# A change to a kernel

A Trainium2 kernel in Tile. Each change is traced through the code before it is run; then its result is given, and at the end why.

## The inputs

From the reference program:

~~~python
D_MODEL = 1024
BATCH = 1
SEQ = 2048
DEPTH = 1
CHUNK = 64
Q_BLOCK = 128
MEM_LEN = 256
EPS = 1e-6
MLA_HEADS = 4
MLA_Q_RANK = 256
MLA_KV_RANK = 128
MLA_NOPE = 64
MLA_ROPE = 32
MLA_V = 128
ROPE_THETA = 10000.0
FOX_HEADS = 4
FOX_DIM = 64
CHK_HEADS = 4
CHK_DIM = 64
CHK_LEFT = 8
BAND = (CHK_LEFT + 1) * CHUNK
REL_MAX = 128
REL_SIZE = (CHUNK - 1) + REL_MAX + 1
A_WIDTH = MLA_HEADS * MLA_V
B_WIDTH = FOX_HEADS * FOX_DIM
C_WIDTH = CHK_HEADS * CHK_DIM
MIX_WIDTH = A_WIDTH + B_WIDTH + C_WIDTH
IN_SIZES = (MLA_Q_RANK, MLA_KV_RANK, MLA_ROPE,
            B_WIDTH, B_WIDTH, B_WIDTH, FOX_HEADS,
            C_WIDTH, C_WIDTH, C_WIDTH)
IN_WIDTH = sum(IN_SIZES)
IN_SPLIT_POINTS = tuple(int(v) for v in np.cumsum(IN_SIZES)[:-1])
CROSS_HEADS = 4
CROSS_DIM = 128
CROSS_WIDTH = CROSS_HEADS * CROSS_DIM
FFN_HIDDEN = ((-(-(8 * D_MODEL) // 3) + 255) // 256) * 256
kernel_name = 'hybrid_mla_fox_chunkrel_block'
_drawn_inputs = setup_inputs
def setup_inputs(seed: int = 0) -> dict:
    key = jax.random.key(seed)
    ks = jax.random.split(key, 24)
    def nrm(k, shape, fan_in):
        return jax.random.normal(k, shape, jnp.float32) * (fan_in ** -0.5)
    def gain(k, shape):
        return 1.0 + 0.05 * jax.random.normal(k, shape, jnp.float32)
    L = DEPTH
    return {
        'x': jax.random.normal(ks[0], (BATCH, SEQ, D_MODEL), jnp.float32),
        'mem': jax.random.normal(ks[1], (BATCH, MEM_LEN, D_MODEL), jnp.float32),
        'norm_mix': gain(ks[2], (L, D_MODEL)),
        'w_in': nrm(ks[3], (L, D_MODEL, IN_WIDTH), D_MODEL),
        'q_norm': gain(ks[4], (L, MLA_Q_RANK)),
        'w_uq': nrm(ks[5], (L, MLA_Q_RANK, MLA_HEADS * (MLA_NOPE + MLA_ROPE)), MLA_Q_RANK),
        'kv_norm': gain(ks[6], (L, MLA_KV_RANK)),
        'w_ukv': nrm(ks[7], (L, MLA_KV_RANK, MLA_HEADS * (MLA_NOPE + MLA_V)), MLA_KV_RANK),
        'f_bias': jax.random.uniform(ks[8], (L, FOX_HEADS), jnp.float32, minval=1.0, maxval=4.0),
        'rel_bias': 0.3 * jax.random.normal(ks[9], (L, CHK_HEADS, REL_SIZE), jnp.float32),
        'out_norm': gain(ks[10], (L, MIX_WIDTH)),
        'w_o': nrm(ks[11], (L, MIX_WIDTH, D_MODEL), MIX_WIDTH),
        'norm_cross': gain(ks[12], (L, D_MODEL)),
        'norm_mem': gain(ks[13], (L, D_MODEL)),
        'w_cq': nrm(ks[14], (L, D_MODEL, CROSS_WIDTH), D_MODEL),
        'w_ckv': nrm(ks[15], (L, D_MODEL, 2 * CROSS_WIDTH), D_MODEL),
        'w_co': nrm(ks[16], (L, CROSS_WIDTH, D_MODEL), CROSS_WIDTH),
        'norm_ffn': gain(ks[17], (L, D_MODEL)),
        'w_gu': nrm(ks[18], (L, D_MODEL, 2 * FFN_HIDDEN), D_MODEL),
        'w_down': nrm(ks[19], (L, FFN_HIDDEN, D_MODEL), FFN_HIDDEN),
        'final_norm': gain(ks[20], (D_MODEL,)),
    }
def setup_inputs(seed=0):
    import zlib
    import numpy as np
    out = dict(_drawn_inputs(seed))
    spreads = {}
    factors = {'norm_cross': 8.0, 'norm_mem': 8.0, 'norm_ffn': 8.0}
    for name, (base, spread) in spreads.items():
        noise = np.random.default_rng([zlib.crc32(name.encode()), seed]).standard_normal(out[name].shape)
        drawn = base * np.exp(spread * noise) if base else spread * noise
        out[name] = jnp.asarray(drawn.astype(out[name].dtype))
    for name, factor in factors.items():
        out[name] = (out[name] * factor).astype(out[name].dtype)
    return out
~~~

## The kernel

This version passes the check below. Parts that the changes do not touch are left out, as marked.

~~~python
from contextlib import ExitStack
import concourse.bass as bass
import concourse.tile as tile
from concourse import mybir
from concourse.masks import make_identity
from concourse._compat import with_exitstack
F32 = mybir.dt.float32
F32R = mybir.dt.float32r
BF16 = mybir.dt.bfloat16
AF = mybir.ActivationFunctionType
ALU = mybir.AluOpType
PSUM = bass.MemoryType.PSUM
P = 128
S = 2048
D = 1024
KT = D // P
MEM = 256
EPS = 1e-6
NCH = 4
CH = 512
HALF = 1024
FF = 2816
NF = FF // P
BIG = 1.0e30
MLA_SCALE = 96.0 ** -0.5
CROSS_SCALE = 128.0 ** -0.5
@with_exitstack
def kernel_body(ctx: ExitStack, tc: tile.TileContext, a: dict, out: bass.AP, dbg=None):
    nc = tc.nc
    dbg = dbg or {}
    def f32(ap):
        return ap.bitcast(F32)
    def pool(es, name, **k):
        return es.enter_context(tc.tile_pool(name=name, bufs=1, reuse_waits="tile", **k))
    def scratch(shape, name):
        if name in dbg:
            return dbg[name]
        return tc.dram_tile(shape, F32, name=name)
    s_mqn = [[scratch([2, P, CH], f"s_mqn{m}_{c}") for c in range(NCH)] for m in range(2)]
    s_mqr = [scratch([2, P, CH], f"s_mqr{c}") for c in range(NCH)]
    s_mk = [[scratch([2, P, CH], f"s_mk{m}_{c}") for c in range(NCH)] for m in range(2)]
    s_kpe = [scratch([2, 32, CH], f"s_kpe{c}") for c in range(NCH)]
    s_mv = [scratch([2, CH, 512], f"s_mv{c}") for c in range(NCH)]
    s_qk = [[scratch([2, P, CH], f"s_qk{m}_{c}") for c in range(NCH)] for m in range(8)]
    s_fcv = [scratch([CH, 8, P], f"s_fcv{c}") for c in range(NCH)]
    s_cum = scratch([2, 2, 4, 16, P], "s_cum")
    s_ck = scratch([2, P, 4, MEM], "s_ck")
    s_cv = scratch([2, P, 2, 512], "s_cv")
    s_y = [scratch([CH, D], f"s_y{c}") for c in range(NCH)]
    s_x2 = [scratch([CH, D], f"s_x2_{c}") for c in range(NCH)]
# ... lines 51 to 57 stand in the diff
    ident = const.tile([P, P], F32, name="ident")
    make_identity(nc, ident)
    mask_d = const.tile([P, CH], F32, name="mask_d")
    nc.gpsimd.memset(mask_d, 0.0)
    nc.gpsimd.affine_select(out=mask_d[:, CH - P:CH], in_=mask_d[:, CH - P:CH], pattern=[[-1, P]],
                            compare_op=ALU.is_ge, fill=BIG, base=0, channel_multiplier=1)
    gains = const.tile([P, 48], F32, name="gains")
    G_MIX, G_OUT, G_CROSS, G_MEM, G_Q, G_KV = 0, 8, 16, 24, 32, 34
    lf = const.tile([P, 16, 4], F32, name="lf")
    s_mask = scratch([8, CH], "s_mask")
    nc.scalar.dma_start(gains[:, 0:35], a["gains"])
    def mm3(ps, pairs, start=True, stop=True):
        seq = []
        for (lh, ll), (rh, rl) in pairs:
            seq += [(lh, rh), (lh, rl), (ll, rh)]
        n = len(seq)
        for i, (l, r) in enumerate(seq):
            nc.tensor.matmul(ps, l, r, start=start and i == 0, stop=stop and i == n - 1)
    epsc = const.tile([P, 1], F32, name="epsc")
    nc.vector.memset(epsc, EPS)
    def rms_newton(ss, sizes):
        n = len(sizes)
        rs = sp.tile([P, 4], F32, name="rms_rs", tag="rms_rs", bufs=4)
        nt = sp.tile([P, 4], F32, name="rms_nt", tag="rms_nt", bufs=4)
        runs = [(0, n)] if len(set(sizes)) == 1 else [(i, i + 1) for i in range(n)]
        for i, j in runs:
            nc.scalar.activation(rs[:, i:j], ss[:, i:j], AF.Ln, bias=epsc, scale=1.0 / sizes[i])
            nc.vector.tensor_scalar(out=nt[:, i:j], in0=ss[:, i:j], scalar1=-0.5 / sizes[i], scalar2=-0.5 * EPS,
                                    op0=ALU.mult, op1=ALU.add)
        nc.scalar.activation(rs[:, 0:n], rs[:, 0:n], AF.Exp, scale=-0.5)
        nc.vector.tensor_mul(nt[:, 0:n], nt[:, 0:n], rs[:, 0:n])
        nc.vector.tensor_mul(nt[:, 0:n], nt[:, 0:n], rs[:, 0:n])
        nc.vector.tensor_scalar(out=nt[:, 0:n], in0=nt[:, 0:n], scalar1=1.5, scalar2=None, op0=ALU.add)
        return rs, nt
    def rms_scale(src, segs, junk, small):
        ss = small.tile([P, 4], F32, name="rms_ss", tag="rms_ss", bufs=4)
        for i, (lo, hi) in enumerate(segs):
            nc.scalar.activation(junk[:, lo:hi], src[:, lo:hi], AF.Square, accum_out=ss[:, i:i + 1])
        return rms_newton(ss, [hi - lo for lo, hi in segs])
    def rms_rows(src, segs, dst, small, junk=None):
        rs, nt = rms_scale(src, segs, dst if junk is None else junk, small)
        for i, (lo, hi) in enumerate(segs):
            nc.vector.tensor_scalar(out=dst[:, lo:hi], in0=src[:, lo:hi], scalar1=rs[:, i:i + 1],
                                    scalar2=nt[:, i:i + 1], op0=ALU.mult, op1=ALU.mult)
    def transpose_split(hts, goff, hpool, ppool, tag, bufs, ptag="tp", pbufs=2):
# ... lines 103 to 106 left out
    def transpose_steps(hts, goff, hpool, ppool, tag, bufs, ptag="tp", pbufs=2):
        hs, ls = [], []
        n = len(hts) * P
        def one(kt):
            ps = ppool.tile([P, CH], F32, name="tr_ps", tag=ptag, bufs=pbufs)
            for t, ht in enumerate(hts):
# ... lines 113 to 116 left out
            nc.scalar.mul(th, ps[:, 0:n], g)
            nc.vector.scalar_tensor_tensor(out=tl, in0=ps[:, 0:n], scalar=g, in1=f32(th),
                                           op0=ALU.mult, op1=ALU.subtract)
            hs.append(th)
            ls.append(tl)
        return [lambda kt=kt: one(kt) for kt in range(KT)], (hs, ls)
    def split(raw, hi, lo):
        nc.vector.tensor_copy(hi, raw)
        nc.gpsimd.tensor_sub(lo, raw, f32(hi))
    def split_ps(ps, hi, lo):
        nc.scalar.copy(hi, ps)
        nc.vector.tensor_sub(lo, ps, f32(hi))
    with ExitStack() as es:
        xp = pool(es, "p1x")
        op = pool(es, "p1o")
        hp = pool(es, "p1h")
        wp = pool(es, "p1w")
        stp = pool(es, "p1st")
        pp = pool(es, "p1p", space=PSUM)
        BLK = [420, 512, 512, 512]
        def load_wk(b, k, home=None):
            if home:
                wh, wl = home
            else:
                wh = wp.tile([P, 512], F32R, name=f"wh{b}", tag="wh", bufs=11)
                wl = wp.tile([P, 512], F32R, name=f"wl{b}", tag="wl", bufs=11)
            wr = wp.tile([P, 512], F32, name=f"wr{b}", tag="wr", bufs=4)
# ... lines 144 to 147 left out
            nc.vector.tensor_copy(wh[:, 0:o], wr[:, 0:o])
            eng = nc.gpsimd if k % 2 else nc.vector
            eng.tensor_sub(wl[:, 0:o], wr[:, 0:o], f32(wh[:, 0:o]))
            return wh, wl
        def load_block(b):
            return [load_wk(b, k) for k in range(KT)]
        def load_x(c, src=None, n=CH, goff=G_MIX):
            hs, ls = [], []
            def one(k):
                r = xp.tile([P, CH], F32, name="xr", tag="xr", bufs=3)
                nc.sync.dma_start(r[:, 0:n], (a["xT"] if src is None else src)[k * P:(k + 1) * P, c * CH:c * CH + n])
# ... lines 159 to 161 left out
                nc.scalar.mul(th, r[:, 0:n], g)
                nc.vector.scalar_tensor_tensor(out=tl, in0=r[:, 0:n], scalar=g, in1=f32(th), op0=ALU.mult,
                                               op1=ALU.subtract)
                hs.append(th)
                ls.append(tl)
            return [lambda k=k: one(k) for k in range(KT)], (hs, ls)
        rcol = [sp.tile([P, 4], F32, name=f"rcol{i}") for i in range(5)]
# ... lines 169 to 171 left out
        def stats(c, src=None, n=4):
            ss = sp.tile([P, 4], F32, name="ss", tag="rms_ss", bufs=4)
            for t in range(n):
                ht = xp.tile([P, D], F32, name="ht", tag="ht", bufs=2)
                r0 = c * CH + t * P if src is None else t * P
                nc.sync.dma_start(ht, (a["x"][0] if src is None else src)[r0:r0 + P, :])
                nc.scalar.activation(ht, ht, AF.Square, accum_out=ss[:, t:t + 1])
            rs, nt = rms_newton(ss, [D] * n)
            nc.vector.tensor_mul(rcol[c][:, 0:n], rs[:, 0:n], nt[:, 0:n])
            dg[c] = op.tile([P, 4, P], F32, name="dg", tag="dg", bufs=1)
            for t in range(n):
                nc.vector.tensor_scalar(out=dg[c][:, t, :], in0=ident, scalar1=rcol[c][:, t:t + 1], scalar2=None,
                                        op0=ALU.mult)
        def spread_rows(c, n=4):
            ps = pp.tile([P, CH], F32, name="rb", tag="tp", bufs=2)
# ... lines 187 to 189 left out
            nc.scalar.copy(rb[:, 0:n * P], ps[:, 0:n * P])
            return rb
        def mla_weights():
            r1 = xp.tile([P, 2, 4, P], F32, name="r1", tag="ht", bufs=2)
# ... lines 194 to 197 left out
            r2 = xp.tile([P, 768], F32, name="r2", tag="ht", bufs=2)
# ... lines 199 to 210 left out
        def round_masks():
            mr = xp.tile([8, 2, CH], F32, name="mr", tag="ht", bufs=2)
# ... lines 213 to 218 left out
        def store2(dst, sh, sl, rows=P, eng=None):
            for i, x in enumerate((sh, sl)):
                (eng or nc.sync).dma_start(dst[i], f32(x[0:rows, :]))
        def block0(c, hT, w):
            hh, hl = hT
# ... lines 224 to 226 left out
            def pair(k, t):
                ts = slice(t * P, (t + 1) * P)
                return (hh[k][:, ts], hl[k][:, ts]), (w[k][0][:, 0:n], w[k][1][:, 0:n])
            def tile_(t):
                ps = pp.tile([P, CH], F32, name="mm", tag="mm", bufs=3)
                mm3(ps[:, 0:n], [pair(k, t) for k in range(KT)])
                finish(t, ps)
            def first():
                ps = [pp.tile([P, CH], F32, name="mm", tag="mm", bufs=3) for _ in range(3)]
                ps.append(pp.tile([P, CH], F32, name="m2", tag="m2", bufs=3))
                for k in range(KT):
                    for t in range(4):
                        mm3(ps[t][:, 0:n], [pair(k, t)], start=k == 0, stop=k == KT - 1)
                for t in range(4):
                    finish(t, ps[t])
            def finish(t, ps):
                ck = op.tile([P, 420], F32, name="ck", tag="ck", bufs=2)
                nc.scalar.mul(ck, ps[:, 0:n], rcol[c][:, t:t + 1])
                cq = op.tile([P, 384], F32, name="cq", tag="cq", bufs=4)
                rms_rows(ck, [(0, 256), (256, 384)], cq, sp)
                nc.gpsimd.tensor_copy(kr[:, t, :], ck[:, 384:416])
                nc.gpsimd.tensor_copy(lf[:, c * 4 + t, :], ck[:, 416:420])
                cn.append(cq)
            return ([lambda t=t: tile_(t) for t in range(4)] if c else [first]), (kr, cn)
        def mla(c, kr, cn, mw):
# ... lines 252 to 258 left out
            def rope_k():
                t1 = op.tile([P, 4, 16], F32, name="t1", tag="t1", bufs=2)
                t2 = op.tile([P, 4, 16], F32, name="t2", tag="t2", bufs=2)
                x1, x2 = kr[:, :, 0:16], kr[:, :, 16:32]
                nc.gpsimd.tensor_mul(t1, x1, cosk)
                nc.gpsimd.tensor_mul(t2, x2, sink)
                nc.gpsimd.tensor_sub(kp[:, :, 0:16], t1, t2)
                t3 = op.tile([P, 4, 16], F32, name="t3", tag="t1", bufs=2)
                t4 = op.tile([P, 4, 16], F32, name="t4", tag="t2", bufs=2)
                nc.gpsimd.tensor_mul(t3, x1, sink)
                nc.gpsimd.tensor_mul(t4, x2, cosk)
                nc.gpsimd.tensor_add(kp[:, :, 16:32], t3, t4)
            def turn_c(j):
                ps = pp.tile([P, CH], F32, name="cTp", tag="tp", bufs=2)
# ... lines 273 to 277 left out
                nc.scalar.mul(th, ps, g)
                nc.vector.scalar_tensor_tensor(out=tl, in0=ps, scalar=g, in1=f32(th), op0=ALU.mult, op1=ALU.subtract)
                cT.append((th, tl))
            def turn_k():
                ps = pp.tile([P, CH], F32, name="kpT", tag="tp", bufs=2)
# ... lines 283 to 287 left out
            def queries(m):
                ps = pp.tile([P, CH], F32, name="m2", tag="m2", bufs=3)
                mm3(ps, [((uqh[:, k, m, :], uql[:, k, m, :]), cT[k]) for k in range(2)])
# ... lines 291 to 294 left out
            def rope_q():
                for m in range(2):
                    ps = pp.tile([P, CH], F32, name="m2", tag="m2", bufs=3)
                    mm3(ps, [((uqh[:, k, 2 + m, :], uql[:, k, 2 + m, :]), cT[k]) for k in range(2)])
                    r = op.tile([P, CH], F32, name="r", tag=f"r{m}", bufs=1)
                    nc.vector.tensor_mul(r, ps, tab[:, m, :])
                    rr.append(r)
                nc.vector.tensor_add(rr[0], rr[0], rr[1])
            def rope_q2():
                sh, sl = stage("st")
                nc.scalar.copy(sh, rr[0])
                nc.gpsimd.tensor_sub(sl, rr[0], f32(sh))
                store2(s_mqr[c], sh, sl)
            def keys(m):
                ps = pp.tile([P, CH], F32, name="m2", tag="m2", bufs=3)
                mm3(ps, [((ukh[:, m * P:(m + 1) * P], ukl[:, m * P:(m + 1) * P]), cT[2])])
# ... lines 311 to 313 left out
            def vals(t):
                ts = slice(t * P, (t + 1) * P)
                ps = pp.tile([P, CH], F32, name="m2", tag="m2", bufs=3)
                mm3(ps, [((cT[2][0][:, ts], cT[2][1][:, ts]), (ukh[:, 256:768], ukl[:, 256:768]))])
# ... lines 318 to 324 left out
        def block1(c, hT, w, t):
            hh, hl = hT
            ts = slice(t * P, (t + 1) * P)
            ps = pp.tile([P, CH], F32, name="mm", tag="mm", bufs=3)
            mm3(ps, [((hh[k][:, ts], hl[k][:, ts]), w[k]) for k in range(KT)])
# ... lines 330 to 332 left out
            nc.scalar.mul(sv[:, :, 0:64], psv, rc)
            nc.vector.scalar_tensor_tensor(out=sv[:, :, 64:128], in0=psv, scalar=rc, in1=f32(sv[:, :, 0:64]),
                                           op0=ALU.mult, op1=ALU.subtract)
            nc.sync.dma_start(s_fcv[c][t * P:(t + 1) * P, :, :], f32(sv))
        kept = []
        def keep(*store):
            kept.append(store)
            if len(kept) > 1:
                store2(*kept.pop(0), eng=nc.scalar)
        def block23(b, c, hT, w, last=False):
            hh, hl = hT
            def tile_(m):
                ms = slice(m * P, (m + 1) * P)
                ps = pp.tile([P, CH], F32, name="mm", tag="mm", bufs=3)
                mm3(ps, [((w[k][0][:, ms], w[k][1][:, ms]), (hh[k], hl[k])) for k in range(KT)])
                sh, sl = stage("st")
                r = stp.tile([P, CH], F32, name="r", tag="rq", bufs=1)
                nc.vector.scalar_tensor_tensor(out=r, in0=ps, scalar=-0.125 if m < 2 else 1.0, in1=rb[c], op0=ALU.mult,
                                               op1=ALU.mult)
                nc.scalar.copy(sh, r)
                nc.gpsimd.tensor_sub(sl, r, f32(sh))
                (keep if last else store2)(s_qk[(b - 2) * 4 + m][c], sh, sl)
            return [lambda m=m: tile_(m) for m in range(4)]
        def forget():
            fp = op
            fb = fp.tile([P, 4], F32, name="fb")
            nc.scalar.dma_start(fb, a["f_bias"].partition_broadcast(P).rearrange("p o f -> p (o f)"))
# ... lines 360 to 363 left out
            nc.vector.tensor_scalar(out=u, in0=z, scalar1=-1.0, scalar2=None, op0=ALU.mult)
            nc.vector.tensor_tensor(out=v, in0=z, in1=u, op=ALU.min)
            nc.scalar.activation(e, v, AF.Exp)
            nc.vector.tensor_scalar(out=u, in0=e, scalar1=1.0, scalar2=None, op0=ALU.add)
            nc.vector.tensor_scalar(out=v, in0=u, scalar1=-1.0, scalar2=None, op0=ALU.add)
            nc.vector.tensor_sub(v, e, v)
            nc.scalar.activation(e, u, AF.Ln)
            nc.vector.reciprocal(u, u)
# ... lines 372 to 380 left out
            p1 = pp.tile([P, CH], F32, name="fg1", tag="m2", bufs=3)
            nc.tensor.matmul(p1[:, 0:64], tri, zf, start=True, stop=True)
            p2 = pp.tile([P, CH], F32, name="fg2", tag="m2", bufs=3)
# ... lines 384 to 418 left out
        for half in range(2):
# ... lines 420 to 450 left out
        hh, hl = hm
        rm = spread_rows(4, 2)
        for t in range(2):
            ts = slice(t * P, (t + 1) * P)
# ... lines 455 to 472 left out
    with ExitStack() as es:
# ... lines 474 to 478 left out
        pp = pool(es, "app", space=PSUM)
# ... lines 480 to 539 left out
        BT = {}
# ... lines 541 to 549 left out
        def scores(u):
# ... lines 551 to 556 left out
            def plan(t):
# ... lines 558 to 563 left out
                def piece(done, n, first):
# ... lines 565 to 574 left out
                    while b < n:
# ... lines 576 to 580 left out
                        dst = ps[:, b * P:(b + run) * P]
                        if kind == "M":
                            rows = 100 if c == g else 96
                            seq = [(u.qa[0:rows, qs], kk[0][0:rows, ks]), (u.qa[0:96, qs], kk[1][0:96, ks]),
                                   (u.qb[0:96, qs], kk[0][0:96, ks])]
                        else:
                            seq = [(u.qa[:, qs], kk[0][:, ks]), (u.qb[:, qs], kk[1][:, ks])]
# ... lines 588 to 591 left out
                    dst = v.pt[:, done * P:done * P + w]
# ... lines 593 to 599 left out
                    else:
                        b0 = (k0 - (i - 4) + done) * P
                        add = mask_d[:, CH - w:CH] if kind == "F" else BT[h][:, b0:b0 + w]
# ... lines 603 to 606 left out
                def exp():
                    nc.scalar.activation(v.pt[:, 0:nk * P], v.pt[:, 0:nk * P], AF.Exp, bias=v.prev, scale=-1.0,
                                         accum_out=u.l[:, t:t + 1])
# ... lines 610 to 622 left out
        cnt = [0]
        def values(u):
# ... lines 625 to 635 left out
            def tr(b):
                t0, t1 = cover(b)
                ps = pp.tile([P, CH], F32, name="tp", tag="tp", bufs=4)
# ... lines 639 to 641 left out
                hi = ptp.tile([P, CH], F32R, name="pth", tag="pth", bufs=6)
                lo = ptp.tile([P, CH], F32R, name="ptl", tag="ptl", bufs=6)
                cs = slice(t0 * P, t1 * P)
# ... lines 645 to 654 left out
            def pv(b):
                hi, lo, cs = pts.pop(b)
                kv = KV[kind, h, b // 4]
                vs = slice((b % 4) * P, (b % 4 + 1) * P)
                if b == blocks[0]:
                    st.ps = pp.tile([P, CH], F32, name="pv", tag="pv", bufs=1)
                if kind == "M":
                    seq = [(kv[2][:, vs], hi), (kv[3][:, vs], hi), (kv[2][:, vs], lo)]
                else:
                    seq = [(kv[2][:, vs], hi), (kv[2][:, vs], lo)]
                for j, (l, r) in enumerate(seq):
                    nc.tensor.matmul(st.ps[:, cs], l, r[:, cs], start=b == blocks[0] and j == 0,
                                     stop=b == blocks[-1] and j == len(seq) - 1)
            def fin():
                u.osb = ptp.tile([P, CH], F32, name="osb", tag="osb", bufs=2)
                nc.scalar.copy(u.osb, st.ps)
            def out():
                rl = sp.tile([P, 4], F32, name="rl", tag="rl", bufs=4)
                nc.vector.reciprocal(rl, u.l)
                ps = pp.tile([P, CH], F32, name="tp", tag="tp", bufs=4)
# ... lines 675 to 682 left out
                else:
                    ys = ptp.tile([P, 4, n], F32, name="ys", tag="ys", bufs=1)
                    nc.scalar.copy(ys, o[:, :, 0:64])
# ... lines 686 to 690 left out
            for b in blocks:
                def f(b=b):
                    tr(b)
                    pend.append(lambda: pv(b))
                    if b == blocks[-1]:
                        pend.append(fin)
# ... lines 697 to 700 left out
                steps.append(((t1 - t0) * (1 + (3 if kind == "M" else 2) / 4), f))
# ... lines 702 to 711 left out
        held = [("M", 3, 3)]
        order = [o for o in order if o not in held] + held
        def pre(n):
# ... lines 715 to 719 left out
            units.append(prep(kind, h, g))
# ... lines 721 to 725 left out
        for _, s in scores(units[0]):
            s()
        bias_tab(0)
        def spread(steps):
            tot = sum(c for c, _ in steps) or 1
            r, acc = [], 0
            for c, f in steps:
                r.append(((acc + c / 2) / tot, f))
                acc += c
            return r
        for n in range(len(order)):
            if n + AHEAD < len(order):
                pre(n + AHEAD)
            A = scores(units[n + 1]) if n + 1 < len(order) else []
            B = values(units[n])
            seq = [(x, 0, f) for x, f in spread(A)] + [(x, 1, f) for x, f in spread(B)]
            for _, _, f in sorted(seq, key=lambda z: z[:2]):
# ... lines 743 to 752 left out
    with ExitStack() as es:
        xp = pool(es, "ox")
        wp = pool(es, "ow")
        hp = pool(es, "oh")
        rp = pool(es, "or")
        pp = pool(es, "opp", space=PSUM)
        def loadw(src, tag, bufs, k):
            n = src.shape[1]
            th = wp.tile([P, n], F32R, name="wh_", tag=tag + "h", bufs=bufs)
            tl = wp.tile([P, n], F32R, name="wl_", tag=tag + "l", bufs=bufs)
            r = wp.tile([P, n], F32, name="wraw", tag="wraw", bufs=2)
# ... lines 764 to 767 left out
        def load_wq(k):
            th, tl = wqp.tile([P, 512], F32R, name=f"wqh{k}"), wqp.tile([P, 512], F32R, name=f"wql{k}")
            r = wp.tile([P, 512], F32, name="wraw", tag="wraw", bufs=2)
# ... lines 771 to 773 left out
        def load_y(c):
            hts = []
            for t in range(2):
                yt = xp.tile([P, D], F32, name="yt", tag="yt", bufs=3)
                nc.scalar.dma_start(yt, s_y[c // 2][(c % 2) * 256 + t * P:(c % 2) * 256 + (t + 1) * P, :])
                ht = xp.tile([P, D], F32, name="yht", tag="ht", bufs=4)
                rms_rows(yt, [(0, 512), (512, 768), (768, 1024)], ht, sp)
                hts.append(ht)
            return transpose_split(hts, G_OUT, hp, pp, "yT", 16, pbufs=2)
# ... lines 783 to 786 left out
        for c in range(8):
            hh, hl = yT.pop(c)
# ... lines 789 to 796 left out
            for t in range(2):
                ts = slice(t * P, (t + 1) * P)
                r0 = c * 256 + t * P
                rr = slice(r0 % CH, r0 % CH + P)
                xt = rp.tile([P, D], F32, name="xt", tag="xt", bufs=3)
                nc.sync.dma_start(xt, a["x"][0][r0:r0 + P, :])
                for n in range(2):
                    ns = slice(n * 512, (n + 1) * 512)
                    ps = pp.tile([P, CH], F32, name="mm", tag="mm", bufs=6)
                    mm3(ps, [((hh[k][:, ts], hl[k][:, ts]), (wo[k][0][:, ns], wo[k][1][:, ns])) for k in range(KT)])
                    nc.vector.tensor_add(xt[:, ns], ps, xt[:, ns])
                nc.scalar.dma_start(s_x2[c // 2][rr, :], xt)
                ht = rp.tile([P, D], F32, name="xh", tag="xh", bufs=2)
                rms_rows(xt, [(0, D)], ht, sp)
                nc.sync.dma_start(s_h2[c // 2][rr, :], ht)
    with ExitStack() as es:
        xp = pool(es, "cx")
        hp = pool(es, "ch")
        ap_ = pool(es, "ca")
        rp = pool(es, "cr")
        wp = pool(es, "cw")
        pp = pool(es, "cpp", space=PSUM)
        def load_x2(c):
            hts = []
            for t in range(4):
                ht = xp.tile([P, D], F32, name="ht", tag="ht", bufs=4)
                nc.sync.dma_start(ht, s_h2[c][t * P:(t + 1) * P, :])
                hts.append(ht)
            return hts
        def turn(hts):
            return transpose_split(hts, G_CROSS, hp, pp, "xT", 8)
        def cq(h, xT):
            hs = slice(h * P, (h + 1) * P)
            ps = pp.tile([P, CH], F32, name="cq", tag="q", bufs=1)
            mm3(ps, [((wq[k][0][:, hs], wq[k][1][:, hs]), (xT[0][k], xT[1][k])) for k in range(KT)])
# ... lines 832 to 835 left out
        def soft(h, q):
            qh, ql = q
            pt = ap_.tile([P, 4, MEM], F32, name="cp", tag="cp", bufs=2)
            m = sp.tile([P, 4], F32, name="cm", tag="cm", bufs=2)
            l = sp.tile([P, 4], F32, name="cl", tag="cl", bufs=2)
            for t in range(4):
                ts = slice(t * P, (t + 1) * P)
                if t % 2 == 0:
                    ps = pp.tile([P, 2, MEM], F32, name="cs", tag="s", bufs=2)
                mm3(ps[:, t % 2, :], [((qh[:, ts], ql[:, ts]), (mkT[0][:, h, :], mkT[1][:, h, :]))])
                nc.vector.tensor_scalar(out=pt[:, t, :], in0=ps[:, t % 2, :], scalar1=-CROSS_SCALE, scalar2=None,
                                        op0=ALU.mult, op1=ALU.min, accum_out=m[:, t:t + 1])
                nc.scalar.activation(pt[:, t, :], pt[:, t, :], AF.Exp, bias=m[:, t:t + 1], scale=-1.0,
                                     accum_out=l[:, t:t + 1])
            nc.vector.reciprocal(l, l)
# ... lines 851 to 853 left out
        def val(h, pt):
            hs = slice(h * P, (h + 1) * P)
            pts = []
            for b in range(2):
                ps = pp.tile([P, CH], F32, name="ctp", tag="tp", bufs=2)
# ... lines 859 to 863 left out
                pts.append((ph, pl))
            ps = pp.tile([P, CH], F32, name="cpv", tag="pv", bufs=1)
            mm3(ps, [((mv[0][:, b, hs], mv[1][:, b, hs]), pts[b]) for b in range(2)])
# ... lines 867 to 870 left out
        def outp(c, oT, t):
            ts = slice(t * P, (t + 1) * P)
            xt = rp.tile([P, D], F32, name="x3", tag="x3", bufs=3)
            nc.sync.dma_start(xt, s_x2[c][t * P:(t + 1) * P, :])
            for n in range(2):
                ns = slice(n * 512, (n + 1) * 512)
                ps = pp.tile([P, CH], F32, name="co", tag="o", bufs=2)
                mm3(ps, [((oT[h][0][:, ts], oT[h][1][:, ts]), (wc[h][0][:, ns], wc[h][1][:, ns])) for h in range(4)])
                nc.vector.tensor_add(xt[:, ns], ps, xt[:, ns])
            nc.sync.dma_start(s_x3[c][t * P:(t + 1) * P, :], xt)
            ht = rp.tile([P, D], F32, name="xh", tag="xh", bufs=2)
            rs, nt = rms_scale(xt, [(0, D)], ht, sp)
            nc.vector.tensor_mul(rs[:, 0:1], rs[:, 0:1], nt[:, 0:1])
            nc.vector.scalar_tensor_tensor(out=ht, in0=xt, scalar=rs[:, 0:1], in1=hgain, op0=ALU.mult, op1=ALU.mult)
            nc.sync.dma_start(s_h3[c][t * P:(t + 1) * P, :], ht)
        xT = turn(load_x2(0))
        hgain = wp.tile([P, D], F32, name="hgain")
        nc.sync.dma_start(hgain, a["norm_ffn"].rearrange("o d -> (o d)").partition_broadcast(P))
        wc = []
        for k in range(4):
            r = rp.tile([P, D], F32, name="wraw", tag="x3", bufs=3)
            nc.sync.dma_start(r, a["w_co"][0][k * P:(k + 1) * P, :])
            wc.append((wp.tile([P, D], F32R, name=f"wch{k}"), wp.tile([P, D], F32R, name=f"wcl{k}")))
# ... lines 894 to 896 left out
        for c in range(NCH):
            if c + 1 < NCH:
# ... lines 899 to 901 left out
            for h in range(4):
                nq = cq(h + 1, xT) if h < 3 else None
                npt = soft(h, q)
                if pt is not None:
                    oT.append(val(h - 1, pt))
                if prev is not None:
# ... lines 908 to 910 left out
            if c + 1 < NCH:
                xT = turn(hts)
                q = cq(0, xT)
            oT.append(val(3, pt))
# ... lines 915 to 918 left out
    with ExitStack() as es:
        xp = pool(es, "fx")
        hp = pool(es, "fh")
        gp = pool(es, "fg", side="right")
        wp = pool(es, "fw", side="right")
        hp2 = pool(es, "fh2")
        pp = pool(es, "fpp", space=PSUM)
        w_gu = a["w_gu"][0].rearrange("(k p) n -> p k n", p=P)
        def load_h(c):
            hts = []
            for t in range(4):
                ht = xp.tile([P, D], F32, name="ht", tag="ht", bufs=8)
                nc.sync.dma_start(ht, s_h3[c][t * P:(t + 1) * P, :])
                hts.append(ht)
            return hts
        gp.tile([P, 24], F32, name="pad")
        def bt(n, j):
            hb = hp if n in ("11", "21") else hp2
            return tuple(hb.tile([P, CH], F32R, name=f"b{n}_{j}{x}", tag=f"b{n}_{j}{x}", bufs=1) for x in "hl")
        def split2(raw, tiles, k):
            nc.scalar.copy(tiles[0], raw)
            (nc.gpsimd if k else nc.vector).tensor_sub(tiles[1], raw, f32(tiles[0]))
        def tmp(name, tag=None):
            return gp.tile([P, CH], F32, name=name, tag=tag or name, bufs=1)
        def blocks(h1, h2):
            B = {}
            lo, hi = slice(0, 512), slice(512, 1024)
            t3 = []
            for t in range(4):
                x = xp.tile([P, 512], F32, name="t3", tag="t3", bufs=4)
                nc.gpsimd.tensor_sub(x, h2[t][:, hi], h2[t][:, lo])
                t3.append(x)
            for t in range(4):
                nc.gpsimd.tensor_sub(h2[t][:, lo], h2[t][:, lo], h1[t][:, lo])
            def turn(n, rows):
                B[n] = [bt(n, j) for j in range(4)]
                for j in range(4):
                    ps = pp.tile([P, CH], F32, name="tp", tag="tp", bufs=2)
                    for t in range(4):
                        nc.tensor.transpose(ps[:, t * P:(t + 1) * P], rows[t][:, j * P:(j + 1) * P], ident)
                    nc.scalar.copy(B[n][j][0], ps)
                    nc.vector.tensor_sub(B[n][j][1], ps, f32(B[n][j][0]))
            def after1():
                turn("11", [h[:, lo] for h in h1])
                for t in range(4):
                    nc.gpsimd.tensor_add(h1[t][:, lo], h1[t][:, lo], t3[t])
            def after2():
                turn("21", [h[:, hi] for h in h1])
                for t in range(4):
                    nc.gpsimd.tensor_sub(h1[t][:, hi], h1[t][:, hi], h1[t][:, lo])
            return B, {"p1": after1, "p5": lambda: turn("t1", [h[:, lo] for h in h2]), "p2": after2,
                       "p6": lambda: turn("t2", [h[:, lo] for h in h1]), "p7": lambda: turn("t3", t3),
                       "p3": lambda: turn("22", [h[:, hi] for h in h2]),
                       "p4": lambda: turn("t4", [h[:, hi] for h in h1])}
        def prep_w(f):
            r = []
            for o in (0, FF):
                x = wp.tile([P, 2, CH], F32, name="graw", tag="graw", bufs=3)
                nc.sync.dma_start(x.rearrange("p i (k n) -> p (i k) n", n=P), w_gu[:, :, o + f * P:o + (f + 1) * P])
                r.append(x)
            a11, a12, a21, a22 = r[0][:, 0, :], r[0][:, 1, :], r[1][:, 0, :], r[1][:, 1, :]
            def ws(name):
                return wp.tile([P, CH], F32, name=name, tag=name, bufs=1)
            s1, s2, s3, s4 = ws("s1"), ws("s2"), ws("s3"), ws("s4")
            nc.vector.tensor_add(s1, a21, a22)
            nc.vector.tensor_sub(s2, s1, a11)
            nc.vector.tensor_sub(s3, a11, a21)
# ... lines 986 to 999 stand in the diff
            block(ps, a11, B["11"])
            after.get("p1", lambda: None)()
            p1 = tmp("p1")
            nc.scalar.copy(p1, ps)
            ps = acc("p5")
            block(ps, s1, B["t1"])
            after.get("p5", lambda: None)()
            z5 = tmp("z5")
            nc.scalar.copy(z5, ps)
# ... lines 1009 to 1015 stand in the diff
            block(ps, s2, B["t2"])
# ... lines 1017 to 1023 stand in the diff
            after.get("p7", lambda: None)()
            nc.vector.tensor_add(u2, ps, u2)
            nc.gpsimd.tensor_add(z5, z5, u2)
            ps = acc("p3")
            block(ps, s4, B["22"])
            after.get("p3", lambda: None)()
# ... lines 1030 to 1042 stand in the diff
        for half in range(2):
            for f in range(NF):
                after = {}
                if f == NF - 3 and half == 0:
                    nB, nafter = blocks(load_h(2), load_h(3))
                if f == NF - 1 and half == 0:
                    after = nafter
                gated(half, f, B, after)
            B = nB
    with ExitStack() as es:
        rp = pool(es, "dr")
        wp = pool(es, "dw")
# ... lines 1055 to 1130 stand in the diff
    arrays = {n: np.ascontiguousarray(inputs[n]) for n in _INS}
    u = np.arange(768)
    idx = np.clip(639 - u, -63, 128) + 63
    arrays["rel_ext"] = np.ascontiguousarray(np.tile(np.asarray(inputs["rel_bias"])[0][:, idx], (1, P)))
    arrays["gains"] = np.ascontiguousarray(np.concatenate(
        [np.asarray(inputs[n])[0].reshape(-1, P) for n in ("norm_mix", "out_norm", "norm_cross", "norm_mem", "q_norm",
                                                           "kv_norm")]).T)
    arrays["xT"] = np.ascontiguousarray(np.asarray(inputs["x"])[0].T)
    arrays["memT"] = np.ascontiguousarray(np.asarray(inputs["mem"])[0].T)
    w = np.asarray(inputs["w_in"])[0]
    arrays["w_in"] = np.ascontiguousarray(np.concatenate(
        [w[:, i:j] for i, j in ((0, 416), (1184, 1188), (928, 1184), (1700, 1956), (416, 928), (1188, 1700))], axis=1))
    w = np.asarray(inputs["w_uq"])[0].reshape(256, 4, 96)
    arrays["w_uq"] = np.ascontiguousarray(np.concatenate(
        [w[:, :, 0:64].reshape(256, 256), w[:, :, 64:96].reshape(256, P),
         np.concatenate([w[:, :, 80:96], w[:, :, 64:80]], axis=2).reshape(256, P)], axis=1))
    w = np.asarray(inputs["w_ukv"])[0].reshape(P, 4, 192)
    arrays["w_ukv"] = np.ascontiguousarray(np.concatenate(
        [w[:, :, 0:64].reshape(P, 256), w[:, :, 64:192].reshape(P, 512)], axis=1))
    mask = np.zeros((8, CH), np.float32)
    for r in range(4):
        mask[r, r * P:r * P + 64] = 1.0
        mask[4 + r, r * P + 64:r * P + 128] = -BIG
    arrays["mask_rows"] = mask
    pos = np.arange(S, dtype=np.float32)
# ... lines 1156 to 1164 left out
def kernel(**inputs):
# ... lines 1166 to 1172 left out
    o = nc.dram_tensor("out_0_dram", (1, S, D), F32, kind="ExternalOutput").ap()
# ... lines 1174 to 1177 left out
~~~

## The check

Each version is built for the chip and then run in the instruction-level simulator with its race detector on. The run must end, and the outputs must be finite and agree with the reference within bounds. A version can fail by a data race, a semaphore race, a deadlock, NaN or inf, wrong values, a read of memory that it has not written, or a refusal by the build. The simulator fills memory that was never written with NaN and refuses most reads of bytes that still belong to an earlier tile. Tile gives a tile its slot at its first write; tiles of one tag take their slots in the order in which the code first writes them, while other ready work may be reordered; a deadlock over slots is found when the kernel is built.

## Change 1, to the kernel above

~~~diff
--- before.py
+++ after.py
@@ -51,7 +51,7 @@
     s_x3 = [scratch([CH, D], f"s_x3_{c}") for c in range(NCH)]
     s_h2 = [scratch([CH, D], f"s_h2_{c}") for c in range(NCH)]
     s_h3 = [scratch([CH, D], f"s_h3_{c}") for c in range(NCH)]
-    s_g = [[scratch([P, HALF], f"s_g{i}_{f}") for f in range(NF)] for i in range(2)]
+    s_g = [[[scratch([P, CH], f"s_g{i}_{j}_{x}") for x in range(7)] for j in range(NF // 2)] for i in range(2)]
     nc.scalar.preload_act_table_set("natural_log_exp_and_others")
     const = pool(ctx, "const")
     sp = pool(ctx, "small")
@@ -986,14 +986,16 @@
             nc.vector.tensor_sub(s4, a12, s2)
             res = []
             for i, x in enumerate((a11, s1, a12, s2, s3, s4, a22)):
-                t = tuple(wp.tile([P, CH], F32R, name="aw" + y, tag="aw" + y, bufs=5) for y in "hl")
+                t = tuple(wp.tile([P, CH], F32R, name="aw" + y, tag="aw" + y, bufs=4) for y in "hl")
                 split2(x, t, i % 3)
                 res.append(t)
             return res
         def block(ps, w, b):
             mm3(ps, [((w[0][:, j * P:(j + 1) * P], w[1][:, j * P:(j + 1) * P]), b[j]) for j in range(4)])
+        even = {}
         def gated(half, f, B, after):
             a11, s1, a12, s2, s3, s4, a22 = prep_w(f)
+            pair = gp.tile([P, 2, CH], F32, name="pair", bufs=1) if f % 2 == 0 else None
             def acc(name):
                 return pp.tile([P, CH], F32, name=name, tag="g", bufs=6)
             ps = acc("p1")
@@ -1009,7 +1011,7 @@
             ps = acc("p2")
             block(ps, a12, B["21"])
             after.get("p2", lambda: None)()
-            g1 = tmp("g1")
+            g1 = tmp("g1") if pair is None else pair[:, 0, :]
             nc.vector.tensor_add(g1, ps, p1)
             nc.scalar.activation(g1, g1, AF.Silu)
             ps = acc("p6")
@@ -1017,7 +1019,7 @@
             after.get("p6", lambda: None)()
             u2 = tmp("u2")
             nc.vector.tensor_add(u2, ps, p1)
-            u4 = tmp("u4")
+            u4 = tmp("u4") if pair is None else pair[:, 1, :]
             nc.gpsimd.tensor_add(u4, u2, z5)
             ps = acc("p7")
             block(ps, s3, B["t3"])
@@ -1030,13 +1032,24 @@
             nc.vector.tensor_add(u4, ps, u4)
             nc.scalar.activation(u4, u4, AF.Silu)
             nc.gpsimd.tensor_mul(u4, u4, z5)
-            nc.sync.dma_start(s_g[half][f][:, CH:2 * CH], u4)
             ps = acc("p4")
             block(ps, a22, B["t4"])
             after.get("p4", lambda: None)()
             nc.vector.tensor_add(u2, ps, u2)
             nc.vector.tensor_mul(g1, g1, u2)
-            nc.sync.dma_start(s_g[half][f][:, 0:CH], g1)
+            dst = s_g[half][f // 2]
+            if pair is not None:
+                even[0] = g1, u4
+                nc.sync.dma_start(dst[0], g1)
+                return
+            a11, a21 = even[0]
+            x1, x2, x4 = (xp.tile([P, CH], F32, name=n, tag="t3", bufs=4) for n in ("x1", "x2", "x4"))
+            nc.gpsimd.tensor_add(x1, a21, u4)
+            nc.gpsimd.tensor_sub(a21, a11, a21)
+            nc.gpsimd.tensor_sub(x2, x1, a11)
+            nc.gpsimd.tensor_sub(x4, g1, x2)
+            for d, x in zip(dst[1:], (g1, u4, x1, x2, a21, x4)):
+                nc.sync.dma_start(d, x)
         B, stages = blocks(load_h(0), load_h(1))
         for st in stages.values():
             st()
@@ -1055,76 +1068,97 @@
         gp = pool(es, "dg")
         xp = pool(es, "dx")
         pp = pool(es, "dpp", space=PSUM)
-        GRP = 2
         fgain = xp.tile([P, D], F32, name="fgain")
         acc = [xp.tile([P, D], F32, name=f"acc{t}") for t in range(16)]
-        def load_f(f):
-            g = rp.tile([P, S], F32, name="graw", tag="graw", bufs=2)
-            for i in range(2):
-                nc.sync.dma_start(g[:, i * HALF:(i + 1) * HALF], s_g[i][f])
-            w = rp.tile([P, D], F32, name="draw", tag="draw", bufs=2)
-            nc.sync.dma_start(w, a["w_down"][0][f * P:(f + 1) * P, :])
-            return g, w
-        def split_w(w, eng):
-            wh = wp.tile([P, D], F32R, name="wdh", tag="wdh", bufs=4)
-            wl = wp.tile([P, D], F32R, name="wdl", tag="wdl", bufs=4)
-            nc.vector.tensor_copy(wh, w)
-            eng.tensor_sub(wl, w, f32(wh))
-            return wh, wl
-        def split_c(g, c, eng):
-            cs = slice(c * CH, (c + 1) * CH)
-            gh = gp.tile([P, CH], F32R, name="gh", tag="gh", bufs=14)
-            gl = gp.tile([P, CH], F32R, name="gl", tag="gl", bufs=14)
-            nc.scalar.copy(gh, g[:, cs])
-            eng.tensor_sub(gl, g[:, cs], f32(gh))
-            return gh, gl
-        for f0 in range(0, NF, GRP):
-            raw = [load_f(f) for f in range(f0, f0 + GRP)]
-            engs = (nc.vector, nc.gpsimd) if f0 == 0 else (nc.gpsimd, nc.gpsimd)
-            ws = [split_w(w, engs[0]) for _, w in raw]
-            gs = [[] for _ in raw]
-            for c in range(NCH):
-                for i, (g, _) in enumerate(raw):
-                    gs[i].append(split_c(g, c, engs[i % 2]))
-            ops = list(zip(gs, ws))
-            if f0 == 0:
-                for t in range(16):
-                    nc.scalar.dma_start(acc[t], s_x3[t // 4][(t % 4) * P:(t % 4 + 1) * P, :])
-                nc.sync.dma_start(fgain, a["final_norm"].partition_broadcast(P))
-            for t in range(16):
-                ts = slice((t % 4) * P, (t % 4 + 1) * P)
-                last = f0 + GRP == NF
-                if last:
-                    ss = sp.tile([P, 2], F32, name="ss", tag="ss", bufs=4)
-                    junk = xp.tile([P, 512], BF16, name="junk", tag="junk", bufs=2)
-                for n in range(2):
-                    ns = slice(n * 512, (n + 1) * 512)
-                    ps = pp.tile([P, CH], F32, name="dn", tag="dn", bufs=8)
-                    mm3(ps, [((g[t // 4][0][:, ts], g[t // 4][1][:, ts]), (w[0][:, ns], w[1][:, ns])) for g, w in ops])
-                    nc.vector.tensor_add(acc[t][:, ns], ps, acc[t][:, ns])
-                    if last:
-                        nc.scalar.activation(junk, acc[t][:, ns], AF.Square, accum_out=ss[:, n:n + 1])
-                if last:
-                    v = sp.tile([P, 1], F32, name="v", tag="v", bufs=4)
-                    rs = sp.tile([P, 1], F32, name="rs", tag="rs", bufs=4)
-                    nt = sp.tile([P, 1], F32, name="nt", tag="nt", bufs=4)
-                    nc.vector.tensor_add(v, ss[:, 0:1], ss[:, 1:2])
-                    nc.scalar.activation(rs, v, AF.Sqrt, bias=epsc, scale=1.0 / D)
-                    nc.vector.tensor_scalar(out=v, in0=v, scalar1=-0.5 / D, scalar2=-0.5 * EPS, op0=ALU.mult,
-                                            op1=ALU.add)
-                    nc.vector.reciprocal(rs, rs)
-                    nc.vector.tensor_scalar(out=nt, in0=rs, scalar1=rs, scalar2=v, op0=ALU.mult, op1=ALU.mult)
-                    nc.vector.tensor_scalar(out=rs, in0=nt, scalar1=1.5, scalar2=rs, op0=ALU.add, op1=ALU.mult)
-                    ot = xp.tile([P, D], F32, name="ot", tag="ot", bufs=3)
-                    for n in range(2):
-                        ns = slice(n * 512, (n + 1) * 512)
-                        if n == 0 and t < 15:
-                            nc.scalar.mul(ot[:, ns], acc[t][:, ns], rs)
-                            nc.gpsimd.tensor_mul(ot[:, ns], ot[:, ns], fgain[:, ns])
-                        else:
-                            nc.vector.scalar_tensor_tensor(out=ot[:, ns], in0=acc[t][:, ns], scalar=rs,
-                                                           in1=fgain[:, ns], op0=ALU.mult, op1=ALU.mult)
-                        nc.sync.dma_start(out[t * P:(t + 1) * P, ns], ot[:, ns])
+        lo, hi = slice(0, 512), slice(512, 1024)
+        cnt = [0]
+        def parts(x, p, name, bufs):
+            t = tuple(p.tile([P, CH], F32R, name=name + y, tag=name + y, bufs=bufs) for y in "hl")
+            nc.scalar.copy(t[0], x)
+            cnt[0] += 1
+            (nc.vector if cnt[0] % 3 == 0 else nc.gpsimd).tensor_sub(t[1], x, f32(t[0]))
+            return t
+        def weights(js):
+            raw = []
+            for j in js:
+                w = [rp.tile([P, D], F32, name="draw", tag="draw", bufs=4) for _ in range(2)]
+                for i in range(2):
+                    f = 2 * j + i
+                    nc.sync.dma_start(w[i], a["w_down"][0][f * P:(f + 1) * P, :])
+                b11, b12, b21, b22 = w[0][:, lo], w[0][:, hi], w[1][:, lo], w[1][:, hi]
+                t3 = rp.tile([P, CH], F32, name="t3", tag="t3", bufs=2)
+                t2 = rp.tile([P, CH], F32, name="t2", tag="t2", bufs=2)
+                nc.gpsimd.tensor_sub(t3, b22, b12)
+                nc.gpsimd.tensor_sub(b12, b12, b11)
+                nc.gpsimd.tensor_sub(t2, b22, b12)
+                raw.append({1: b11, 6: t2, 7: t3, 5: b12, 3: b22, 2: b21})
+            r = {p: [parts(x[p], wp, "wd", 14) for x in raw] for p in (1, 6, 7, 5, 3, 2)}
+            for x in raw:
+                nc.gpsimd.tensor_sub(x[6], x[2], x[6])
+            r[4] = [parts(x[6], wp, "wd", 14) for x in raw]
+            return r
+        ROWS = {1: 0, 2: 1, 4: 2, 5: 3, 6: 4, 7: 5, 3: 6}
+        def tokens(half, js, p):
+            r = []
+            for j in js:
+                x = rp.tile([P, CH], F32, name="graw", tag="graw", bufs=3)
+                nc.sync.dma_start(x, s_g[half][j][ROWS[p]])
+                r.append(parts(x, gp, "gd", 10))
+            return r
+        def finish(t):
+            ss = sp.tile([P, 2], F32, name="ss", tag="ss", bufs=4)
+            for n in range(2):
+                ns = slice(n * 512, (n + 1) * 512)
+                junk = xp.tile([P, 512], BF16, name="junk", tag="junk", bufs=1)
+                nc.scalar.activation(junk, acc[t][:, ns], AF.Square, accum_out=ss[:, n:n + 1])
+            v = sp.tile([P, 1], F32, name="v", tag="v", bufs=4)
+            rs = sp.tile([P, 1], F32, name="rs", tag="rs", bufs=4)
+            nt = sp.tile([P, 1], F32, name="nt", tag="nt", bufs=4)
+            nc.vector.tensor_add(v, ss[:, 0:1], ss[:, 1:2])
+            nc.scalar.activation(rs, v, AF.Sqrt, bias=epsc, scale=1.0 / D)
+            nc.vector.tensor_scalar(out=v, in0=v, scalar1=-0.5 / D, scalar2=-0.5 * EPS, op0=ALU.mult, op1=ALU.add)
+            nc.vector.reciprocal(rs, rs)
+            nc.vector.tensor_scalar(out=nt, in0=rs, scalar1=rs, scalar2=v, op0=ALU.mult, op1=ALU.mult)
+            nc.vector.tensor_scalar(out=rs, in0=nt, scalar1=1.5, scalar2=rs, op0=ALU.add, op1=ALU.mult)
+            ot = xp.tile([P, D], F32, name="ot", tag="ot", bufs=2)
+            for n in range(2):
+                ns = slice(n * 512, (n + 1) * 512)
+                if n == 0 and t < 15:
+                    nc.scalar.mul(ot[:, ns], acc[t][:, ns], rs)
+                    nc.gpsimd.tensor_mul(ot[:, ns], ot[:, ns], fgain[:, ns])
+                else:
+                    nc.vector.scalar_tensor_tensor(out=ot[:, ns], in0=acc[t][:, ns], scalar=rs, in1=fgain[:, ns],
+                                                   op0=ALU.mult, op1=ALU.mult)
+                nc.sync.dma_start(out[t * P:(t + 1) * P, ns], ot[:, ns])
+        CHAINS = [[(1, ["11"]), (6, ["12"]), (7, ["21", "22"])], [(5, ["22"]), (3, ["12"])], [(2, ["11"])], [(4, ["21"])]]
+        groups = [[0]] + [[j, j + 1] for j in range(1, NF // 2, 2)]
+        for js in groups:
+            last = js is groups[-1]
+            ws = weights(js)
+            for half in range(2):
+                for chain in CHAINS:
+                    gs = {p: tokens(half, js, p) for p, _ in chain}
+                    if js is groups[0] and half == 0 and chain is CHAINS[0]:
+                        for t in range(16):
+                            nc.scalar.dma_start(acc[t], s_x3[t // 4][(t % 4) * P:(t % 4 + 1) * P, :])
+                        nc.sync.dma_start(fgain, a["final_norm"].partition_broadcast(P))
+                    ps = [pp.tile([P, CH], F32, name="dn", tag="dn", bufs=8) for _ in range(4)]
+                    for p, into in chain:
+                        for t in range(4):
+                            ts = slice(t * P, (t + 1) * P)
+                            seq = []
+                            for (gh, gl), (wh, wl) in zip(gs[p], ws[p]):
+                                seq += [(gh, wh), (gh, wl), (gl, wh)]
+                            for i, (l, r) in enumerate(seq):
+                                nc.tensor.matmul(ps[t], l[:, ts], r, start=p == chain[0][0] and i == 0,
+                                                 stop=i == len(seq) - 1, skip_group_check=True)
+                            for b in into:
+                                x = acc[(2 * half + int(b[0]) - 1) * 4 + t][:, hi if b[1] == "2" else lo]
+                                nc.vector.tensor_add(x, ps[t], x)
+                            if last and chain is CHAINS[2]:
+                                finish(2 * half * 4 + t)
+                            if last and chain is CHAINS[3]:
+                                finish((2 * half + 1) * 4 + t)
 _INS = ["x", "mem", "f_bias", "w_o", "w_cq", "w_ckv", "w_co", "norm_ffn", "w_gu", "w_down", "final_norm"]
 def _arrays(inputs):
     import numpy as np
~~~

### Trace

1. The diff, hunk by hunk.
 - Scratch: `s_g` goes from `[P, HALF]` per (half, f) to seven `[P, CH]` DRAM tiles per (half, pair j), with j in 0..10.
 - `prep_w`: tags `awh`/`awl` go from 5 to 4 slots.
 - `gated` head: adds an `even` dict and a `pair` tile, `[P, 2, CH]`, pool `fg`, 1 slot, for even f.
 - `gated` middle: for even f, `g1` and `u4` become the halves of `pair`.
 - `gated` tail: even f stores `dst[0]`. Odd f makes `x1, x2, x4` in pool `fx` under tag `t3`, 4 slots, overwrites `a21`, and stores six tiles.
 - Down stage: rewritten as seven products per pair. Tags are `draw` 4, `t3`/`t2` 2, `wd` 14, `graw` 3, `gd` 10, PSUM `dn` 8.

2. Algebra of the tail. For pair j, even f gives A11 = `g1`, A21 = `u4`; odd f gives A12, A22. `x1` = A21+A22 = S1, `a21` becomes A11-A21 = S3, `x2` = S1-A11 = S2, and `x4` = A12-S2 = S4. The order `(g1, u4, x1, x2, a21, x4)` fills dst[1..6] with A12, A22, S1, S2, S3, S4. `ROWS = {1: 0, 2: 1, 4: 2, 5: 3, 6: 4, 7: 5, 3: 6}` gives P2 A12, P4 A22, P5 S1, P6 S2, P7 S3, P3 S4. Both sides match.

3. Weights. `t3` = B22-B12; `b12` becomes T1 = B12-B11; `t2` = B22-T1 = T2; later `x[6]` = B21-T2, the negative of T4. Chain 0 adds P1 to C11, P1+P6 to C12, and P1+P6+P7 to C21 and C22. Chain 1 adds P5 to C22 and P5+P3 to C12. Chain 2 adds P2 to C11. Chain 3 adds A22*(B21-T2) to C21. These are the four Winograd sums. `t2` is overwritten only after `parts` read it, an ordinary tracked dependency.

4. PSUM chain. Is a later product legal on a bank already read by VectorE? `start` is true only for the first product's i = 0, on the full 512 columns. The Trainium skill's PSUM page says such a matmul clears and then sets the bits, later ones without it add, and a synchronised read in mid-group is allowed. Each `ps[t]` is one whole bank and Tile orders the add against the next matmul. Eight `dn` slots fill eight banks and each chain needs 4. No fault. Whether `skip_group_check` is an accepted argument cannot be seen here.

5. Indices of the down stage. `groups` is [0], [1,2], ..., [9,10], eleven pairs = NF//2. The `acc` index `(2 * half + int(b[0]) - 1) * 4 + t` runs 0..15. `finish` on chain 2 covers rows whose C12 was closed by chain 1; chain 3 likewise after C22. Live slots: `wd` 7*2 = 14; `gd` 6 for chain 0 plus 4 for chain 1 = 10; `draw` 4, `t2`/`t3` 2 each. Each request is met by tiles whose readers come earlier in the code.

6. Space in the down stage, per partition: `wd` 14*2*2048 = 57344; `draw` 16384, `t3` 4096, `t2` 4096, `graw` 6144; `gd` 40960; `fgain` 4096, `acc` 65536, `junk` 1024, `ot` 8192. The sum is 207872. The usable size is about 208 KiB, leaving about 5,000. `const` takes 512+2048+192+256+32 = 3040. The printed `small` tags come to about 1312 with 32-byte padding. That leaves about 600 for `small` tiles in left-out lines, so a refusal for space is not shown and not excluded.

7. Space in the gate stage: `pair` adds 4096 bytes, and one slot fewer in each of `awh`, `awl` removes 4096. Neutral. `aw` tiles with 4 slots: each is consumed by one `block` in allocation order a11, s1, a12, s2, s3, s4, a22, the order of products p1, p5, p2, p6, p7, p3, p4. This closes.

8. Slot of `pair`. Is one slot enough? `pair` of f = 0 is first written by `nc.vector.tensor_add(g1, ps, p1)`. It is read by f = 1's tail, and its last accesses are the `a11` store and the `a21` store. `pair` of f = 2 waits for these, which are all earlier in the code. First trips work, provided the tail of the odd trip can run.

9. Tag `t3` in `xp`. Who else holds it? `blocks` writes `x = xp.tile([P, 512], F32, name="t3", tag="t3", bufs=4)` four times. The readers are `after1` (the add into `h1`) and `"p7": lambda: turn("t3", t3)`. For the first half all stages run before the loop (`for st in stages.values(): st()`), so the four slots are free by f = 1. Then f = 1, 3, ..., 17 take three slots each, and their stores release them. Those trips close.

10. Trip f = 19, half 0. `if f == NF - 3 and half == 0:` with NF = 22 is f = 19, an odd trip. `blocks(load_h(2), load_h(3))` runs before `gated(0, 19, ...)` and first-writes four `t3` tiles, filling all four slots. Their stages run only where `if f == NF - 1 and half == 0: after = nafter` holds, in the call for f = 21. The tail of f = 19 then first-writes `x1` by `nc.gpsimd.tensor_add(x1, a21, u4)`, tag `t3`. It needs one of the four to be released. `turn("t3", t3)` reads every one of the four for each j, up to j = 3, so none is released before that whole stage.

11. Could that stage run ahead of `x1`, since other ready work may be reordered? Follow f = 20. Its `g1` and `u4` lie in `pair`, whose single slot still belongs to f = 18's pair, read by `x1`, `x2` and the `a21` subtraction of f = 19. So `tensor_add(g1, ps, p1)` of f = 20 is blocked. It holds tmp `p1` (1 slot) and the p2 bank. `u4 = u2 + z5` is blocked too, and with it the in-place `tensor_add(u2, ps, u2)`, so the banks of p7, p3 and p4 stay held. Four of the six `g` banks are held.

12. Trip f = 21. `acc("p1")` takes the fifth bank, but `nc.scalar.copy(p1, ps)` waits for tmp `p1`. `acc("p5")` takes the sixth, but its copy waits for `z5`, also 1 slot and still needed by f = 20. `acc("p2")` finds no bank, so `block(ps, a12, B["21"])` cannot run, and neither can p6 and p7, first-written after it under the same tag.

13. Do the turns still get through? `turn("t3")` writes tiles `b t3_j`, one slot each, whose old contents are read by `block(ps, s3, B["t3"])` of f = 21. That block is behind step 12's wait. Its transposes use `tp`, two banks, drained only by `nc.scalar.copy(B[n][j][0], ps)` into those slots; at most two j could be transposed, not four. Earlier, `turn("21")` already waits for the p2 block of f = 21. So the cycle closes: `x1` (f = 19) waits for `t3` slots, these for `turn("t3")` of f = 21, that for p7's block at f = 21, that for `g` banks, those for `pair` at f = 20, and that for `x1`'s readers at f = 19.

14. Weighing. The down stage's algebra, PSUM use and slots hold. Space is tight but unproven. The slot cycle at f = 19 to 21 rests entirely on printed lines and holds on every schedule, because first writes within a tag keep code order. The build's slot allocation is expected to find it. The smaller rival is a refusal for space in the down stage.

Verdict before the run: it deadlocks (chance of passing: 3 in 100).

### Result

The version deadlocked.

~~~text
DeadlockException: Deadlock detected!
Tile x1_21037 (needed by I-21040, InstTensorTensor from kernel.py::1047) is waiting for a slot of tag 't3' of pool 'fx' (bufs=4); all of that tag's slots are held by t3_20876, t3_20878, t3_20880, t3_20882.
Tile pair_21090 (needed by I-21134, InstTensorTensor from kernel.py::1015) is waiting for a slot of tag 'pair' (without tag= or offset=, a tile's tag is its name) of pool 'fg' (bufs=1); all of that tag's slots are held by pair_20751.
Tile graw_21770 (needed by I-21771, InstDMACopy from kernel.py::977) is waiting for a slot of tag 'graw' (without tag= or offset=, a tile's tag is its name) of pool 'fw' (bufs=3); all of that tag's slots are held by graw_21201, graw_21621, graw_21623.
Tile p1_21292 (needed by I-21293, InstTensorCopy from kernel.py::1005) is waiting for a slot of tag 'p1' (without tag= or offset=, a tile's tag is its name) of pool 'fg' (bufs=1); all of that tag's slots are held by p1_21104.
Tile p2_21345 (needed by I-21346, InstMatmult from kernel.py::75) is waiting for a slot of tag 'g' of pool 'fpp' (bufs=6); all of that tag's slots are held by p1_21239, p2_21121, p3_21167, p4_21183, p5_21294, p7_21152.
Tile awh_21235 (needed by I-21237, InstTensorCopy from kernel.py::939) is waiting for a slot of tag 'awh' (without tag= or offset=, a tile's tag is its name) of pool 'fw' (bufs=4); all of that tag's slots are held by awh_21219, awh_21223, awh_21227, awh_21231.
Tile z5_21343 (needed by I-21344, InstTensorCopy from kernel.py::1010) is waiting for a slot of tag 'z5' (without tag= or offset=, a tile's tag is its name) of pool 'fg' (bufs=1); all of that tag's slots are held by z5_21119.
Tile b21_0h_21358 (needed by I-21371, InstTensorCopy from kernel.py::959) is waiting for a slot of tag 'b21_0h' (without tag= or offset=, a tile's tag is its name) of pool 'fh' (bufs=1); all of that tag's slots are held by b21_0h_17728.
[cut]
~~~

## Trying a fix

Step 10: x1_21037 waits for `t3` of `fx`, held by t3_20876, t3_20878, t3_20880 and t3_20882; steps 11 to 13 close it through pair_21090; the message is cut. `blocks` must not run before f = 19's tail; moving it to f = 20 needs no further space.

~~~diff
--- before.py
+++ after.py
@@ -1057,5 +1057,5 @@
             for f in range(NF):
                 after = {}
-                if f == NF - 3 and half == 0:
+                if f == NF - 2 and half == 0:
                     nB, nafter = blocks(load_h(2), load_h(3))
                 if f == NF - 1 and half == 0:
~~~

At f = 20 the four `t3` tiles wait only for the stores of f = 19. That trip writes no `x1`, and f = 21 calls `turn("t3", t3)` before its tail, so every holder is released first. No tile is added. The remaining risk is the down stage and its numerics, not yet run. The printed slot counts there close, so a pass is likelier. Chance of passing: 80 in 100.

The patched version passed the check.

The run confirms that starting `blocks` at f = 20 cures the fault for the check; the patched version was not run on a chip. "wait only for the stores of f = 19" is false: those tiles fill three slots, and the fourth has an earlier holder. "must not run" is too strong: a separate tag for `x1, x2, x4`, at 2048 bytes a slot, would be another place to mend, if the space allows; it was not run. One trip of lead for the loads is given up.

## Why change 1 failed

The deciding rule, from the stated check, is that a slot is granted at first write, in code order within a tag; it is freed only after its tile's last access. Before the change `blocks` alone used tag `t3` in `fx`, and `g1` and `u4` were stored directly, so filling all four slots two trips before their last reader blocked nothing.

On a chip. The build stops while the instructions are being ordered, so no program exists and nothing reaches a chip.

The trace in hindsight. Right outcome by the right cause. Step 10 decided it, with steps 11 to 13 closing the cycle. Step 8 is false in "its last accesses are the `a11` store and the `a21` store": `dst[0]` is stored in the even trip, and the last access to `a11` is `nc.gpsimd.tensor_sub(x2, x1, a11)` in the odd trip. The slot conclusion stands. Step 13 is false in "drained only by `nc.scalar.copy(B[n][j][0], ps)`": `nc.vector.tensor_sub(B[n][j][1], ps, f32(B[n][j][0]))` reads the bank too. That only holds the bank longer, so the cycle stands.

The 207872 bytes of step 6 and the sum of 3040 recount correctly. Its open doubt about space, and the doubt of step 4 about `skip_group_check`, which rested on unseen builder behaviour, are settled for the build and simulator by the patched version, which keeps that down stage unchanged.

To carry over. When a change borrows a tag that another routine also fills, find the trip in which that routine takes so many slots that too few remain for the new tiles, and the later trip that releases them, and check whether the new tile's first write falls between the two. Then follow any single-slot tile that spans trips, such as `pair`, to see whether the releasing trip can still be reached.
